# A change to a kernel

A Trainium2 kernel in Tile. Each change is traced through the code before it is run; then its result is given, and at the end why.

## The inputs

From the reference program:

~~~python
D_MODEL = 1024
BATCH = 1
SEQ = 512
DEPTH = 2
CTX_LEN = 256
GRID_W = 64
ROPE_THETA = 10000.0
NORM_EPS = 1e-6
QBLOCK = 128
HEAD_DIM = 64
GROUP_W = D_MODEL // 4
MIX_W = 4 * GROUP_W
A_HEADS = GROUP_W // HEAD_DIM
A_KV_HEADS = A_HEADS // 2
SSM_HEAD_DIM = 64
SSM_HEADS = GROUP_W // SSM_HEAD_DIM
SSM_STATE = 128
SSM_GROUPS = 2
SSM_CONV = 3
SSM_CHUNK = 64
SSM_CONV_CH = GROUP_W + 2 * SSM_GROUPS * SSM_STATE
C_HEADS = GROUP_W // HEAD_DIM
C_KV_HEADS = C_HEADS // 2
WINDOW = 128
MLA_HEADS = 4
MLA_V_DIM = GROUP_W // MLA_HEADS
MLA_NOPE = 64
MLA_ROPE = 32
MLA_Q_RANK = 192
MLA_KV_RANK = 128
D_FF = 2816
FFN_CONV = 3
A_COLS = (A_HEADS + 2 * A_KV_HEADS) * HEAD_DIM
B_COLS = GROUP_W + SSM_CONV_CH + 2 * SSM_HEADS
C_COLS = (C_HEADS + 2 * C_KV_HEADS) * HEAD_DIM
D_COLS = MLA_Q_RANK + MLA_KV_RANK + MLA_ROPE
IN_COLS = A_COLS + B_COLS + C_COLS + D_COLS
IN_SPLITS = [A_COLS, A_COLS + B_COLS, A_COLS + B_COLS + C_COLS]
~~~

The reference program's inputs, by name, type and shape:

~~~text
x: float32 [1, 512, 1024]
c: float32 [1, 1024]
ctx: float32 [1, 256, 1024]
c_ctx: float32 [1024]
norm1_w: float32 [2, 1024]
w_mod: float32 [2, 1024, 6144]
b_mod: float32 [2, 6144]
w_in: float32 [2, 1024, 2408]
attn_q_norm: float32 [2, 64]
attn_k_norm: float32 [2, 64]
ssm_conv_w: float32 [2, 768, 3]
ssm_conv_b: float32 [2, 768]
ssm_dt_bias: float32 [2, 2, 4]
ssm_a_log: float32 [2, 2, 4]
ssm_d: float32 [2, 4]
ssm_norm_w: float32 [2, 256]
win_sink: float32 [2, 4]
mla_q_norm: float32 [2, 192]
mla_w_uq: float32 [2, 192, 384]
mla_kv_norm: float32 [2, 128]
mla_w_ukv: float32 [2, 128, 512]
w_out: float32 [2, 1024, 1024]
norm2_w: float32 [2, 1024]
ffn_w_up: float32 [2, 1024, 5632]
ffn_conv_w: float32 [2, 2816, 3]
ffn_conv_b: float32 [2, 2816]
ffn_w_down: float32 [2, 2816, 1024]
final_norm_w: float32 [1024]
~~~

## The kernel

This version passes the check below. Parts that the changes do not touch are left out, as marked.

~~~python
from contextlib import ExitStack
import numpy as np
import concourse.bass as bass
import concourse.tile as tile
from concourse import mybir
from concourse._compat import with_exitstack
F32 = mybir.dt.float32
F32R = mybir.dt.float32r
BF16 = mybir.dt.bfloat16
I32 = mybir.dt.int32
AF = mybir.ActivationFunctionType
ALU = mybir.AluOpType
AX = mybir.AxisListType
D = 1024
SEQ = 512
CTX = 256
TOK = SEQ + CTX
DEPTH = 2
KD = D // 128
D_FF = 2816
NJ = D_FF // 128
HD = 64
GRID_W = 64
THETA = 10000.0
EPS = 1e-6
NEG = -1e30
QS = HD ** -0.5
DS = 96 ** -0.5
GROUPS = (2, 4, 6, 8, 10, 12, 14, 16, 19)
LOOK = 3
AHEAD = 10
NA, NC, NS = 0, 0, 12
WY = 4
WA, WC, WM, WD = 0.3, 0.3, 1.3, 1.0
N_S3 = 41
N_W4 = 16
N_TINY = 27
SD = (1, 3)
E4 = True
STEP = 256
NP1 = 4
WP = 0.6
WQ, DQ = 0, 0
V0, V1, HC = 3, 0, 12
TK = 2
POOLK = (1, 3, 5, 7)
UPS = [(j, i) for j in range(NJ) for i in (1, 0)]
LASTM = 4
HA, HB = 0, 2
H2 = [(slice(0, 256), 0), (slice(256, SEQ), 0)]
LAT = slice(0, SEQ)
CT = slice(SEQ, TOK)
SEG = [LAT, CT]
SEGW = [SEQ, CTX]
LC = [(LAT, 0), (CT, 1)]
PARTS = [
    ("n1", 8), ("n2", 8), ("bmod", 48), ("qn", 1), ("kn", 1), ("scw", 18), ("scb", 6), ("snw", 2),
    ("sd", 2), ("mqn", 2), ("mkn", 1), ("fcw", 66), ("fcb", 22), ("sink", 4), ("dtb", 8), ("alog", 8),
]
POFF = {}
# ... lines 61 to 64 left out
NPAR = _o
CONSTS = [("ident", 128), ("ones", 128), ("sel", 2), ("fnw", 8), ("cosA", 512), ("sinA", 512), ("cosM", 512),
          ("sinM", 512), ("uf", 128), ("ub", 128), ("bones", 128)]
N_CON0 = 266
COFF = {}
_o = 0
for _n, _w in CONSTS:
    COFF[_n] = (_o, _w)
    _o += _w
NCON = _o
SWAP16 = [(i + 16) % 32 for i in range(32)]
SWAP8 = [(i // 16) * 16 + (i + 8) % 16 for i in range(32)]
T_AQ, T_AK, T_CQ, T_CK, T_Z, T_X, T_B, T_C, T_DQ, T_DX, T_DKV = 0, 2, 3, 5, 6, 8, 10, 12, 14, 15, 16
NT_IN = 17
@with_exitstack
def trunk(ctx: ExitStack, tc: tile.TileContext, a, out):
    nc = tc.nc
    pe, act, dve, pool = nc.tensor, nc.scalar, nc.vector, nc.gpsimd
    P1 = ctx.enter_context(tc.tile_pool(name="keep", bufs=1))
    PW = ctx.enter_context(tc.tile_pool(name="work", bufs=2))
    PX = ctx.enter_context(tc.tile_pool(name="spill", bufs=1, space=bass.MemoryType.DRAM))
    xd = PX.tile([128, KD, TOK], F32, name="xd")
    PS = ctx.enter_context(tc.tile_pool(name="ps", bufs=2, space=bass.MemoryType.PSUM))
    def b2(name):
        return PS.tile([128, 1024], F32, tag="b2", name=name, bufs=2)
    def b1(name):
        return PS.tile([128, 512], F32, tag="b1", name=name, bufs=4)
    def acc(name, segs):
        return [b1(name)[:, 0:SEGW[s]] for s in segs]
    def acc2(name, segs):
        t = b2(name)
        return [t[:, SEG[s]] for s in segs]
    def s3(name, dt=F32, shape=(TOK,)):
        n = int(np.prod(shape))
        t = PW.tile([128, TOK], dt, tag="s3", name=name, bufs=N_S3)[:, :n]
        if len(shape) == 2:
            t = t.rearrange("p (a b) -> p a b", b=shape[1])
        elif len(shape) == 3:
            t = t.rearrange("p (a b c) -> p a b c", b=shape[1], c=shape[2])
        return t
    def w4(name, shape=(1024,), dt=F32R):
        n = int(np.prod(shape))
        t = PW.tile([128, 1024], dt, tag="w4", name=name, bufs=N_W4)[:, :n]
        if len(shape) == 2:
            t = t.rearrange("p (a b) -> p a b", b=shape[1])
        elif len(shape) == 3:
            t = t.rearrange("p (a b c) -> p a b c", b=shape[1], c=shape[2])
        return t
    def tiny(name, w=48):
        return PW.tile([128, 48], F32, tag="tiny", name=name, bufs=N_TINY)[:, :w]
    def mm(out, lhsT, rhs, start, stop, **kw):
        pe.matmul(out, lhsT, rhs, start=start, stop=stop, **kw)
    def split(hi, lo, src):
        act.copy(hi, src)
        dve.tensor_tensor(lo, src, hi.bitcast(F32), op=ALU.subtract)
    def psplit(hi, lo, src):
        act.copy(hi, src)
        pool.tensor_tensor(lo, src, hi.bitcast(F32), op=ALU.subtract)
    def run(*streams):
        live = [[g, w, 0.0] for g, w in streams]
        while live:
            s = min(live, key=lambda e: e[2])
            try:
                next(s[0])
                s[2] += 1.0 / s[1]
            except StopIteration:
                live.remove(s)
    def waits(n):
        for _ in range(n):
            yield
    def chain(*gens):
        for g in gens:
            yield from g
    x = []
    def get_x(src, sl=slice(0, TOK), new=True):
        if new:
            x[:] = [s3(f"x{m}") for m in range(KD)]
        for m in range(KD):
            nc.sync.dma_start(x[m][:, sl], src[:, m, sl])
    cT = P1.tile([128, KD, 2], F32, tag="cT", name="cT")
    con = P1.tile([128, NCON], F32, tag="con", name="con")
    par = [P1.tile([128, NPAR], F32, tag=f"par{l}", name=f"par{l}") for l in range(DEPTH)]
    cb = P1.tile([128, 3, 128], BF16, tag="cb", name="cb")
    nc.sync.dma_start(cT, a["cT"])
    nc.sync.dma_start(par[0], a["par"][0])
    nc.sync.dma_start(con[:, :N_CON0], a["con"][:, :N_CON0])
    def C(n):
        o, w = COFF[n]
        return con[:, o:o + w]
    def par_at(l, n, i=0, w=1):
        o, _ = POFF[n]
        return par[l][:, o + i:o + i + w]
    ident, ones, bones = C("ident"), C("ones"), C("bones")
    cact = P1.tile([128, KD, 32], F32, tag="cact", name="cact")
    dve.memset(cact, 0.0)
    act.activation(cact[:, :, 0:2], cT, AF.Silu)
    mod = [P1.tile([128, 2, 48], F32, tag=f"mod{l}", name=f"mod{l}") for l in range(DEPTH)]
    def mod_chunks(l, chs):
        for ch in chs:
            ps = b1("psm")
            for c in range(2):
                for q in range(2):
                    wm = w4("wm", (4, 256), F32)
                    nc.sync.dma_start(wm, a["wmod"][l, 2 * ch + c, q])
                    for g in range(4):
                        mm(ps[32 * g:32 * g + 32, 256 * c:256 * c + 256], cact[:, 4 * q + g, :], wm[:, g, :], q == 0, q == 1,
                           tile_position=(0, 32 * g))
                yield
            row = s3("mrow", F32, (512,))
            act.copy(row, ps)
            for i in range(4):
                mm(ps[:, 2 * i:2 * i + 2], row[:, 128 * i:128 * i + 128], C("sel"), True, True)
            dve.tensor_tensor(
                mod[l][:, :, 4 * ch:4 * ch + 4], ps[:, 0:8].rearrange("p (i t) -> p t i", t=2),
                par_at(l, "bmod", 4 * ch, 4).unsqueeze(1).to_broadcast([128, 2, 4]), op=ALU.add)
            yield
    def mod_pool(l, chs):
        for hc in [2 * ch + c for ch in chs for c in range(2)]:
            accs = s3("macc", F32, (2, 256))
            for q in range(2):
                wm = w4("wm", (4, 256), F32)
                nc.sync.dma_start(wm, a["wmod"][l, hc, q])
                for g in range(4):
                    first = q == 0 and g == 0
# ... lines 189 to 195 left out
            for t in range(2):
                for i in range(2):
                    mm(ps[:, 2 * t + i:2 * t + i + 1], accs[:, t, 128 * i:128 * i + 128], ones[:, 0:1], True, True)
            dve.tensor_tensor(
                mod[l][:, :, 2 * hc:2 * hc + 2], ps[:, 0:4].rearrange("p (t i) -> p t i", i=2),
                par_at(l, "bmod", 2 * hc, 2).unsqueeze(1).to_broadcast([128, 2, 2]), op=ALU.add)
            yield
    def load_w(src, n=KD * 128):
        raw = w4("raw", (1024,), F32)[:, :n]
        nc.sync.dma_start(raw, src)
        hl = (w4("whi")[:, :n], w4("wlo")[:, :n])
        split(*hl, raw)
        return hl
# ... lines 209 to 223 left out
    def rstd_cols(ps, n, w):
        y = tiny("ny", w)
        for _ in rstd_steps(ps, n, w, y):
            pass
        return y
    def bcast(cols, segs, tiles, heads=1):
        for s, ps in zip(segs, tiles):
            for i in range(SEGW[s] // 128):
                for e in range(heads):
                    j = (SEG[s].start // 128 + i) * heads + e
                    n = 128 // heads
                    src, dst = cols[:, j:j + 1].to_broadcast([128, n]), ps[n * e:n * e + n, 128 * i:128 * i + 128]
                    if heads == 1:
                        pe.transpose(dst, src, ident)
                    else:
                        mm(dst, src, ident, True, True, tile_position=(0, n * e))
        return tiles
    def tok_sums(ps, sqs, segs, rhs, w=1):
        for s in segs:
            for j in range(SEG[s].start // 128, SEG[s].stop // 128):
                for i, (sq, r) in enumerate(sqs):
                    mm(ps[:, w * j:w * j + w], sq[:r, 128 * j:128 * j + 128], rhs[:r, :], i == 0, i == len(sqs) - 1)
    class Norm:
        def __init__(self, parts, mods=None, srcs=()):
            self.parts, self.mods, self.srcs, self.ps, self.hls = parts, mods, srcs, None, None
            self.sq, self.hi, self.lo, self.t, self.gens = {}, [], [], {}, []
        def prefetch(self):
            self.hls = [load_w(src) for src in self.srcs]
        def start(self, i, wait=0):
            self.gens.append(self.stats(i, wait))
        def tick(self, n=1):
            for _ in range(n):
                if self.gens and next(self.gens[0], self) is self:
                    self.gens.pop(0)
        def drain(self):
            while self.gens:
                self.tick()
        def square(self, m, sl, eng):
            n = m if m in (0, 7) else 9
            if n == 9:
                sq = s3("sq")
            else:
                if n not in self.sq:
                    self.sq[n] = s3(f"sq{n}")
                sq = self.sq[n]
            act.activation(sq[:, sl], x[m][:, sl], AF.Square)
            if n == 9:
                eng.tensor_tensor(self.sq[0][:, sl], self.sq[0][:, sl], sq[:, sl], op=ALU.add)
# ... lines 272 to 288 left out
        def scales(self, half):
            l, wname, isc, _ = self.mods
            if half == 0:
                self.sct = tiny("msc", 16).rearrange("p (s k) -> p s k", k=8)
            b = 4 * half
            dve.scalar_tensor_tensor(self.sct[:, :, b:b + 4], mod[l][:, :, isc * 8 + b:isc * 8 + b + 4], 1.0,
                                     par_at(l, wname, b, 4).unsqueeze(1).to_broadcast([128, 2, 4]),
                                     op0=ALU.add, op1=ALU.mult)
        def first(self, i, k):
            sl, s = self.parts[i]
            if i == 0 and k % 4 == 0:
                self.scales(k // 4)
            t = s3("ht")[:, :sl.stop - sl.start]
            dve.scalar_tensor_tensor(t, x[k][:, sl], self.sct[:, s, k:k + 1], self.ps[:, sl], op0=ALU.mult, op1=ALU.mult)
            self.t[i, k] = t
# ... lines 304 to 323 left out
    def first_item(norm, tiles, halfway=None):
        def load():
            if norm.hls is None:
                norm.prefetch()
            return norm.hls
# ... lines 329 to 373 left out
        return load, begin, 4
    def gemm(items):
        posts = []
        def step():
            for g in list(posts):
                if next(g, posts) is posts:
                    posts.remove(g)
        w = items[0][0]()
        for i, (_, begin, *late) in enumerate(items):
            late = late[0] if late else 0
            quanta, post = begin(w)
            for q, _ in enumerate(quanta):
                if q == late and i + 1 < len(items):
                    w = items[i + 1][0]()
                step()
                yield
            if next(post, posts) is not posts:
                posts.append(post)
        while posts:
            step()
            yield
# ... lines 395 to 408 left out
    def mixers(l, norm, halfway, mods):
# ... lines 410 to 413 left out
        QW = TOK if wc else SEQ
        def in_tile(t, segs, post, mw=128):
            def begin(hl):
                take, rest = post()
                return dense(take, hl, h, segs, mw, STEP), rest
            return (lambda: load_w(a["win"][l, t]), begin)
        def rope(dst, src, cos, sin, mask, rows=slice(0, 128)):
            sh = s3("rsh")
            dve.stream_shuffle(sh[rows, LAT], src[rows, LAT], mask)
            dve.tensor_tensor(dst[rows, LAT], src[rows, LAT], cos[rows], op=ALU.mult)
            pool.tensor_tensor(sh[rows, LAT], sh[rows, LAT], sin[rows], op=ALU.mult)
            dve.tensor_tensor(dst[rows, LAT], dst[rows, LAT], sh[rows, LAT], op=ALU.add)
        class Half:
            def __init__(self, prep, score, todo, vhl, yf, hh, tok0, sink, ctxq):
                self.__dict__.update(locals())
# ... lines 429 to 481 left out
        def values(hf):
            yp = b1("psy")
            vhl = hf.vhl()
            def pr(i, kt, c0, c1):
                if hf.ctxq:
                    return hf.pb[:, i, kt, c0:c1]
                return hf.pa[i][:, kt, c0:c1] if kt < 4 else hf.pb[:, i, kt - 4, c0:c1]
# ... lines 489 to 495 left out
            t = PW.tile([64, 256], F32, tag="yt", name="yt", bufs=1)
            act.copy(t, yp[64:128, 0:256])
            dve.tensor_tensor(hf.yf()[64 * hf.hh:64 * hf.hh + 64, hf.tok0:hf.tok0 + 256], yp[0:64, 0:256], t, op=ALU.add)
        def attention(halves):
            units = []
            for hf in halves:
                units += [(hf, 0)] if hf.ctxq else [(hf, 0), (hf, 1)]
            got = {}
            n = len(units)
            for i in range(n + LOOK + 1):
                for j in range(i, min(n, i + AHEAD + 1)):
                    units[j][0].prep()
                if i < n:
                    got[i] = scores(*units[i])
                j = i - LOOK - 1
                if j >= 0 and (j + 1 == n or units[j + 1][1] == 0):
                    values(units[j][0])
                j = i - LOOK
                if 0 <= j < n:
                    turn(*units[j], got.pop(j))
                yield
        ALL6 = [(j, j, 0, 256) for j in range(6)]
        CTX2 = [(0, 4, 0, 256), (1, 5, 0, 256)]
        def once(f):
            box = []
            def g():
                if not box:
                    box.append(f())
                return box[0]
            return g
        def gqa(q, k, vt, sinkp, banded, ys):
            kmap = [(0, 256, 0), (512, 256, 256), (256, 256, 512)] if banded else [(0, TOK, 0)]
            cpos = 256 if banded else 512
# ... lines 529 to 532 left out
                def get_kv(r0=r0, kv=kv):
                    kh, kl = s3("kh", F32R), s3("kl", F32R)
                    for s0, n, d0 in kmap:
                        for r in (slice(0, 64), slice(64, 128)):
                            act.copy(kh[r, d0:d0 + n], k[r0, s0:s0 + n])
                        for r in (slice(0, 64), slice(64, 128)):
                            pool.tensor_tensor(kl[r, d0:d0 + n], k[r0, s0:s0 + n], kh[r0, d0:d0 + n].bitcast(F32),
                                              op=ALU.subtract)
                    vhl = s3("vhl", F32R, (6, 128))
                    psplit(vhl[:, :, 0:64], vhl[:, :, 64:128], vt[:, :, 64 * kv:64 * kv + 64])
                    ys.append(s3("yf"))
                    return kh, kl, vhl, ys[-1]
# ... lines 545 to 549 left out
                    def get_q(kv=kv, rh=rh, rl=rl):
                        qh = s3("qh", F32R)
                        act.copy(qh[rh, :QW], q[kv][rh, :QW])
                        pool.tensor_tensor(qh[rl, :QW], q[kv][rh, :QW], qh[rh, :QW].bitcast(F32), op=ALU.subtract)
                        return qh
                    get_q = once(get_q)
                    def prep(get_kv=get_kv, get_q=get_q):
                        get_kv()
                        get_q()
                    def sink(hd=hd):
                        return None if sinkp is None else (sinkp[0][:, hd:hd + 1], sinkp[1][:, hd:hd + 1])
                    def sc_mm(ps, q0, c0, w, masks=(), get_kv=get_kv, get_q=get_q, rh=rh):
                        kh, kl = get_kv()[:2]
                        qh = get_q()
                        qs = slice(q0, q0 + 128)
                        for o in range(0, w, 512):
                            n = min(512, w - o)
                            mm(ps[:, o:o + n], qh[:, qs], kh[:, c0 + o:c0 + o + n], True, False)
                            ms = [m for m in masks if o <= m[1] < o + n]
                            mm(ps[:, o:o + n], qh[rh, qs], kl[rh, c0 + o:c0 + o + n], False, not ms)
                            for i, (mi, mo) in enumerate(ms):
                                mm(ps[:, mo:mo + 128], cb[:, 0, :], cb[:, mi, :], False, i == len(ms) - 1)
                    def vhl(get_kv=get_kv):
                        return get_kv()[2]
                    def yf(get_kv=get_kv):
                        return get_kv()[3]
# ... lines 576 to 600 left out
                        def score(ps, qi, sc_mm=sc_mm):
                            sc_mm(ps, 512 + 128 * qi, cpos, CTX)
# ... lines 603 to 607 left out
            def post():
                sq, qw = s3("sq"), s3("qw")
                def take(s, p):
                    act.activation(sq[:, SEG[s]], p, AF.Square)
                    act.activation(qw[:, SEG[s]], p, AF.Copy, scale=w)
                return take, rest(sq, qw)
            def rest(sq, qw):
                pn = b1("psn")
                tok_sums(pn, [(sq, 128)], segs, bones[:, 0:128:64], 2)
                y = rstd_cols(pn, HD, 12 if len(segs) > 1 else 8)
                rope(dst, qw, C("cosA"), C("sinA"), SWAP16)
                yield
                yield
                rs = bcast(y, segs, acc2("psr", segs), 2)
                dve.tensor_tensor(dst[:, LAT], dst[:, LAT], rs[0], op=ALU.mult)
                if len(segs) > 1:
                    dve.tensor_tensor(dst[:, CT], qw[:, CT], rs[1], op=ALU.mult)
                yield
# ... lines 626 to 633 left out
        def v_item(j, box=[]):
            def load():
                if j == 0:
                    vta.append(s3("vta", F32, (6, 128)))
                    vtc.append(s3("vtc", F32, (6, 128)))
                    box[:] = [(k0, k1, load_w(a["wv"][l][:, 264 * k0:264 * k1], (k1 - k0) * 264))
                              for k0, k1 in ((0, 3), (3, 6), (6, 8))]
            def begin(_):
                pv = b1("psv")
                sl = slice(128 * j, 128 * j + 128)
                def quanta():
                    for k0, k1, hl in box:
                        for k in range(k0, k1):
                            wsl = slice((k - k0) * 264, (k - k0) * 264 + 264)
                            for jj, (hh, wi) in enumerate(((h[0], 0), (h[1], 0), (h[0], 1))):
                                mm(pv[:, 0:264], hh[k][:, sl], hl[wi][:, wsl], k == 0 and jj == 0,
                                   k == KD - 1 and jj == 2)
                        yield
                def post():
                    act.copy(vta[0][:, j, :], pv[:, 0:128])
                    act.copy(vtc[0][:, j, :], pv[:, 128:256])
                    dve.tensor_copy(dtr[:, j, :], pv[:, 256:264])
                    yield
# ... lines 657 to 659 left out
        def c_post(sc, segs, box):
            def post():
                dst = s3("cqk")
                box.append(dst)
                qw = s3("qw", F32, (SEQ,))
                def take(s, p):
                    act.activation(dst[:, CT] if s else qw, p, AF.Copy, scale=sc)
                return take, rest(dst, qw)
            def rest(dst, qw):
                rope(dst, qw, C("cosA"), C("sinA"), SWAP16)
                yield
            return post
# ... lines 672 to 674 left out
        def d_post(box, segs, r, then=None):
            def post():
                box.append(s3("dlow"))
                t = box[-1]
                def take(s, p):
                    act.copy(t[0:r, SEG[s]], p[0:r])
                return take, then() if then else iter(())
            return post
        def norm_split(srcs, n, segs, res):
            W = TOK if len(segs) > 1 else SEQ
# ... lines 685 to 704 left out
        def q_then():
            mqn = tiny("mqn", 2)
            dve.tensor_scalar(mqn, par_at(l, "mqn", 0, 2), DS, None, op0=ALU.mult)
            kr.append(s3("kr"))
            rr = slice(64, 96)
            rope(kr[0], dq[1], C("cosM"), C("sinM"), SWAP8, rr)
            act.copy(kr[0][rr, CT], dq[1][rr, CT])
            yield from norm_split([(dq[0], 128, mqn[:, 0:1]), (dq[1], 64, mqn[0:64, 1:2])], 192, qsegs, d_low)
        ckv = []
        def kv_then():
            yield from norm_split([(dkv[0], 128, par_at(l, "mkn"))], 128, both, ckv)
        d_items = [in_tile(T_DQ, qsegs, d_post(dq, qsegs, 128)), in_tile(T_DX, both, d_post(dq, both, 96, q_then), 96),
                   in_tile(T_DKV, both, d_post(dkv, both, 128, kv_then))]
        zs, xbc = [], []
        hw = tiny("hw", 24)
        dve.tensor_scalar(hw, par_at(l, "scw", 0, 24), 0.5, None, op0=ALU.mult)
        def x_post(i, segs):
            W = TOK if len(segs) > 1 else SEQ
            def post():
                c = s3("cv")
                def take(s, p):
                    b, e, w = SEG[s].start, SEG[s].stop, SEGW[s]
                    act.activation(c[:, b:e], p, AF.Identity, bias=hw[:, 18 + i:19 + i], scale=hw[:, 3 * i + 1:3 * i + 2])
                    dve.scalar_tensor_tensor(c[:, b + 1:e], p[:, 0:w - 1], hw[:, 3 * i:3 * i + 1], c[:, b + 1:e],
                                             op0=ALU.mult, op1=ALU.add)
                    dve.scalar_tensor_tensor(c[:, b:e - 1], p[:, 1:w], hw[:, 3 * i + 2:3 * i + 3], c[:, b:e - 1],
                                             op0=ALU.mult, op1=ALU.add)
                return take, rest(c)
            def rest(c):
                dst, th = s3(f"xbc{i}"), s3("th")
                xbc.append(dst)
                act.activation(th[:, :W], c[:, :W], AF.Tanh)
                dve.scalar_tensor_tensor(dst[:, :W], th[:, :W], 1.0, c[:, :W], op0=ALU.add, op1=ALU.mult)
                yield
            return post
        def z_post():
            zs.append(s3("zs"))
            zh, th = s3("zh"), s3("th")
            def take(s, p):
                act.activation(th[:, SEG[s]], p, AF.Tanh, scale=0.5)
                act.activation(zh[:, SEG[s]], p, AF.Copy, scale=0.5)
            return take, z_rest(zh, th)
        def z_rest(zh, th):
            dve.scalar_tensor_tensor(zs[-1][:, :QW], th[:, :QW], 1.0, zh[:, :QW], op0=ALU.add, op1=ALU.mult)
            yield
        b_items = []
        for i in range(6):
            segs = both if i < 4 else qsegs
            b_items.append(in_tile(T_X + i, segs, x_post(i, segs)))
        b_items += [in_tile(T_Z + i, qsegs, z_post) for i in range(2)]
        y_b = []
        def c8(t):
            return t.rearrange("p (c e) -> p c e", e=8)
        def dch(t):
            return t.rearrange("p (d c h) -> p d c h", d=2, c=6)
        def cdh(t):
            return t.rearrange("p (c d h) -> p d c h", c=6, d=2)
        def col(t, d, c):
            return t[:, 24 * d + 4 * c:24 * d + 4 * c + 4]
        def scan():
            xs, bm, cm = xbc[0:2], xbc[2:4], xbc[4:6]
            v, e_, s_, r_, s2 = (tiny(n) for n in ("dtv", "dte", "dts", "dtp", "dt2"))
            dve.tensor_tensor(c8(v), dtr, par_at(l, "dtb", 0, 8).unsqueeze(1).to_broadcast([128, 6, 8]), op=ALU.add)
            act.activation(e_, v, AF.Abs)
            act.activation(e_, e_, AF.Exp, scale=-1.0)
            dve.tensor_scalar(s_, e_, 2.0, None, op0=ALU.add)
            dve.reciprocal(s_, s_)
            dve.tensor_tensor(s_, s_, e_, op=ALU.mult)
            dve.tensor_tensor(s2, s_, s_, op=ALU.mult)
            dve.tensor_scalar(r_, s2, 1.0 / 17, None, op0=ALU.mult)
            for n in (15, 13, 11, 9, 7, 5, 3):
                dve.scalar_tensor_tensor(r_, r_, 1.0 / n, s2, op0=ALU.add, op1=ALU.mult)
            dve.scalar_tensor_tensor(r_, r_, 1.0, s_, op0=ALU.add, op1=ALU.mult)
            dve.tensor_scalar(v, v, 0.0, None, op0=ALU.max)
            dt, an, dta = tiny("dt"), tiny("an", 8), tiny("dta")
            dve.scalar_tensor_tensor(dt, r_, 2.0, v, op0=ALU.mult, op1=ALU.add)
            act.activation(an, par_at(l, "alog", 0, 8), AF.Exp)
            dve.scalar_tensor_tensor(c8(dta), c8(dt), -1.0, an.unsqueeze(1).to_broadcast([128, 6, 8]),
                                     op0=ALU.mult, op1=ALU.mult)
            cs, tot, wd, dec, dtd = (tiny(n) for n in ("cs", "tot", "wd", "dec", "dtd"))
            ps = b1("pscs")
            for d in range(2):
                mm(ps[:, 24 * d:24 * d + 24], C("uf" if d == 0 else "ub"), c8(dta)[:, :, 4 * d:4 * d + 4], True, True)
            mm(ps[:, 48:96], ones, dta, True, True)
            act.copy(cs, ps[:, 0:48])
            act.copy(dch(tot), cdh(ps[:, 48:96]))
            act.activation(dec, tot, AF.Exp)
            dve.tensor_tensor(tot, tot, cs, op=ALU.subtract)
            act.activation(wd, tot, AF.Exp)
            act.copy(dch(dtd), cdh(dt))
            dve.tensor_tensor(wd, wd, dtd, op=ALU.mult)
            yield
            order = [4, 5, 0, 1, 2, 3]
            seqs = ([4, 5, 0, 1, 2, 3], [5, 4, 3, 2, 1, 0])
            xtk = [s3("xtk", F32, (3, 256)) for _ in range(2)]
            btk = [s3("btk", F32, (3, 256)) for _ in range(2)]
            hin = [s3("hin", F32, (3, 256)) for _ in range(4)]
            def xt(c):
                return xtk[c // 3][:, c % 3, :]
            def bt(c):
                return btk[c // 3][:, c % 3, :]
            def hs(c, d):
                return hin[2 * d + c // 3][:, c % 3, :]
            for c in (4, 5, 0, 3, 1, 2):
                sl = slice(128 * c, 128 * c + 128)
                pt = b1("pxb")
                for i, src in enumerate(xs + bm):
                    pe.transpose(pt[:, 128 * i:128 * i + 128], src[:, sl], ident)
                act.copy(xt(c), pt[:, 0:256])
                act.copy(bt(c), pt[:, 256:512])
                yield
            def heads(t):
                return t.rearrange("p (h q) -> p h q", q=64)
            def wide(t):
                return t.unsqueeze(2).to_broadcast([128, 4, 64])
            def pass_on(i):
                xw = s3("xw", F32, (2, 256))
                for d in range(2):
                    c, nx = seqs[d][i], seqs[d][i + 1]
                    pool.tensor_tensor(heads(xw[:, d]), heads(xt(c)), wide(col(wd, d, c)), op=ALU.mult)
                    ps = b1("pstt")
                    for g in range(2):
                        mm(ps[:, 128 * g:128 * g + 128], bt(c)[:, 128 * g:128 * g + 128], xw[:, d, 128 * g:128 * g + 128],
                           True, True)
                    if i == 0:
                        act.copy(hs(nx, d), ps[:, 0:256])
                    else:
                        pool.tensor_tensor(heads(hs(nx, d)), heads(hs(c, d)), wide(col(dec, d, c)), op=ALU.mult)
                        dve.tensor_tensor(hs(nx, d), hs(nx, d), ps[:, 0:256], op=ALU.add)
            y_b.extend(xs)
            def decays(c):
                if E4:
                    ce, ee = w4("ec", (2, 512), F32), w4("e", (2, 4, 128), F32)
                    ecs, es = [ce[:, 0], ce[:, 1]], [ee[:, 0], ee[:, 1]]
                else:
                    ecs, es = [s3("ec", F32, (512,)) for _ in range(2)], [s3("e", F32, (4, 128)) for _ in range(2)]
                for d in range(2):
                    ps = b1("pscr")
                    for hd in range(4):
                        pe.transpose(ps[:, 128 * hd:128 * hd + 128], col(cs, d, c)[:, hd:hd + 1].to_broadcast([128, 128]),
                                     ident)
                    act.activation(ecs[d], ps, AF.Exp)
                    for hd in range(4):
                        act.activation(es[d][:, hd, :], ps[:, 128 * hd:128 * hd + 128], AF.Relu, scale=-1.0,
                                       bias=col(cs, d, c)[:, hd:hd + 1])
                if E4:
                    act.activation(ee, ee, AF.Exp, scale=-1.0)
                else:
                    for e in es:
                        act.activation(e, e, AF.Exp, scale=-1.0)
                return ecs, es
            def groups(t):
                return t.rearrange("p (g l) -> p g l", l=128).unsqueeze(2).to_broadcast([128, 2, 2, 128])
            def weights(c, ecs, es):
                sl = slice(128 * c, 128 * c + 128)
                psg = b1("psg")
                for g in range(2):
                    mm(psg[:, 128 * g:128 * g + 128], bm[g][:, sl], cm[g][:, sl], True, True)
                gm = s3("gm", F32, (2, 256))
                for d in range(2):
                    tri = C("uf" if d == 0 else "ub").unsqueeze(1).to_broadcast([128, 2, 128])
                    dve.tensor_tensor(gm[:, d].rearrange("p (g l) -> p g l", l=128),
                                      psg[:, 0:256].rearrange("p (g l) -> p g l", l=128), tri, op=ALU.mult)
                    e4 = es[d].rearrange("p (g h) l -> p g h l", h=2)
                    dve.tensor_tensor(e4, e4, groups(gm[:, d]), op=ALU.mult)
                    for g in range(2):
                        e3 = ecs[d][:, 256 * g:256 * g + 256].rearrange("p (h q) -> p h q", q=128)
                        eng = dve if d else pool
                        eng.tensor_tensor(e3, e3, cm[g][:, sl].unsqueeze(1).to_broadcast([128, 2, 128]), op=ALU.mult)
            def outputs(c, ecs, es):
                sl = slice(128 * c, 128 * c + 128)
                yp = [b1("psyb") for _ in range(2)]
                xd_ = s3("xdt", F32, (2, 256))
                for d in range(2):
                    pool.tensor_tensor(heads(xd_[:, d]), heads(xt(c)), wide(col(dtd, d, c)), op=ALU.mult)
                for hd in range(4):
                    r = 64 * (hd % 2)
                    o = yp[hd // 2][r:r + 64, 0:128]
                    offs = [d for d in range(2) if c != (4, 5)[d]]
                    for i, d in enumerate(offs):
                        mm(o, hs(c, d)[:, 64 * hd:64 * hd + 64], ecs[d][:, 128 * hd:128 * hd + 128], i == 0,
                           False, tile_position=(0, r))
                    for d in range(2):
                        mm(o, xd_[:, d, 64 * hd:64 * hd + 64], es[d][:, hd, :], not offs and d == 0, d == 1,
                           tile_position=(0, r))
                for t in range(2):
                    dve.scalar_tensor_tensor(y_b[t][:, sl], xs[t][:, sl], par_at(l, "sd", t), yp[t][:, 0:128],
                                             op0=ALU.mult, op1=ALU.add)
            seq = order if wc else order[2:]
            got = {}
            for i in range(5):
                pass_on(i)
                yield
                if i in SD:
                    got[SD.index(i)] = decays(seq[SD.index(i)])
                    yield
            for i in range(len(seq) + 2):
                if i < len(seq):
                    if i not in got:
                        got[i] = decays(seq[i])
                        yield
                if 0 <= i - 1 < len(seq):
                    weights(seq[i - 1], *got[i - 1])
                    yield
                if i >= 2:
                    outputs(seq[i - 2], *got.pop(i - 2))
                    yield
            sqs = []
            for t in range(2):
                dve.tensor_tensor(y_b[t][:, :QW], y_b[t][:, :QW], zs[t][:, :QW], op=ALU.mult)
                sq = s3("sq")
                act.activation(sq[:, :QW], y_b[t][:, :QW], AF.Square)
                sqs.append((sq, 128))
                yield
            yield
            pn = b1("psn")
            tok_sums(pn, sqs, qsegs, ones[:, 0:1])
            yield
            y = tiny("ny", QW // 128)
            for i, _ in enumerate(rstd_steps(pn, 256, QW // 128, y)):
                if i % 4 == 3:
                    yield
            yield
            rs = bcast(y, qsegs, acc("psr", qsegs))
            yield
            for t in range(2):
                for s, r in zip(qsegs, rs):
                    dve.scalar_tensor_tensor(y_b[t][:, SEG[s]], y_b[t][:, SEG[s]], par_at(l, "snw", t), r, op0=ALU.mult,
                                             op1=ALU.mult)
            yield
        y_d = []
        mla_halves = []
        def mla_prologue():
            wq = [w4("wq", (2, 512)) for _ in range(2)]
            for i, (r, nm) in enumerate(((128, "wuqa"), (64, "wuqb"))):
                wr = w4("raw", (1024,), F32)
                nc.sync.dma_start(wr[:r, :384], a[nm][l])
                split(wq[0][:r, i, :384], wq[1][:r, i, :384], wr[:r, :384])
            wr = w4("raw", (1024,), F32)
            nc.sync.dma_start(wr[:, :512], a["wukv"][l])
            wk = w4("wk", (2, 512))
            split(wk[:, 0], wk[:, 1], wr[:, :512])
# ... lines 947 to 949 left out
            for j in range(6):
                ps = b1("psv")
                sl = slice(128 * j, 128 * j + 128)
                for jj, (hh, wi) in enumerate(((ckh, 0), (ckl, 0), (ckh, 1))):
                    mm(ps[:, 0:256], hh[:, sl], wk[:, wi, 256:512], jj == 0, jj == 2)
                for hd in range(4):
                    split(vd[hd][:, j, 0:64], vd[hd][:, j, 64:128], ps[:, 64 * hd:64 * hd + 64])
                yield
            def up_q(t):
                ps = acc("psq", qsegs)
                for i, r in ((0, 128), (1, 64)):
                    for jj, (wi, lo) in enumerate(((0, 0), (0, 1), (1, 0))):
                        for s, p in zip(qsegs, ps):
                            mm(p, wq[wi][:r, i, 128 * t:128 * t + 128], cqs[i][lo][:r, SEG[s]], i == 0 and jj == 0,
                               i == 1 and jj == 2)
                return ps
# ... lines 966 to 971 left out
            yield
            halves = mla_halves
            for pr in range(2):
                def get_pair(pr=pr):
                    qps = up_q(pr)
                    r = []
                    for hh in range(2):
# ... lines 979 to 981 left out
                        for s, p in zip(qsegs, qps):
                            split(qh_[0:64, SEG[s]], ql_[0:64, SEG[s]], p[rh])
                        q4 = qr[32 * hd:32 * hd + 32, :QW]
                        act.copy(qh_[64:96, :QW], q4)
                        dve.tensor_tensor(ql_[64:96, :QW], q4, qh_[64:96, :QW].bitcast(F32), op=ALU.subtract)
                        r.append([qh_, ql_])
                    kps = acc("psk", both)
                    for jj, (wi, hh) in enumerate(((0, ckh), (0, ckl), (1, ckh))):
                        for s, p in zip(both, kps):
                            mm(p, wk[:, wi, 128 * pr:128 * pr + 128], hh[:, SEG[s]], jj == 0, jj == 2)
# ... lines 992 to 1001 left out
                for hh in range(2):
                    hd = 2 * pr + hh
                    def sc_mm(ps, q0, segs, get_pair=get_pair, hh=hh):
                        qh_, ql_, kh_, kl_ = get_pair()[0][hh]
                        qs = slice(q0, q0 + 128)
                        for jj, (q_, k_) in enumerate(((qh_, kh_), (ql_, kh_), (qh_, kl_))):
                            for o, sl in segs:
                                mm(ps[:, o:o + sl.stop - sl.start], q_[0:96, qs], k_[0:96, sl], jj == 0, jj == 2)
                    def yf(get_pair=get_pair):
                        return get_pair()[1]
                    def vhl(hd=hd):
                        return vd[hd]
                    def no_sink():
                        return None
                    for hb in range(2):
                        def score(ps, qi, hb=hb, sc_mm=sc_mm):
                            sc_mm(ps, 256 * hb + 128 * qi, ((0, LAT), (512, CT)))
                            return TOK, 0
                        halves.append(Half(get_pair, score, ALL6, vhl, yf, hh, 256 * hb, no_sink, False))
                    if wc:
                        def score(ps, qi, sc_mm=sc_mm):
                            sc_mm(ps, 512 + 128 * qi, ((0, CT),))
                        halves.append(Half(get_pair, score, CTX2, vhl, yf, hh, SEQ, no_sink, True))
            yield
        nsink = tiny("nsink", 4)
        dve.tensor_scalar(nsink, par_at(l, "sink", 0, 4), -1.0, None, op0=ALU.mult)
        y_a, y_c = [], []
        run((gemm(a_items + v_items), 1.0))
        def some_mods(n):
            for _ in range(min(n, len(mods))):
                i, hc = mods.pop(0)
                yield from mod_chunks(i, [hc])
        run((gqa(aq, ak, vta[0], None, False, y_a), 1.0), (gemm(c_items), 0.3), (some_mods(NA), WA))
        run((gqa(cq, ck[0], vtc[0], (par_at(l, "sink", 0, 4), nsink), True, y_c), 1.0),
            (gemm(d_items + b_items), 1.5), (some_mods(NC), WC))
        yhi, ylo = [], []
        def y_split(ys):
            for y in ys:
                yhi.append(s3("yhi", F32R))
                ylo.append(s3("ylo", F32R))
                psplit(yhi[-1][:, :QW], ylo[-1][:, :QW], y[:, :QW])
                yield
        def late():
            yield from waits(WY)
            yield from y_split(y_a + y_b + y_c)
        run((chain(scan(), late()), 1.0), (chain(some_mods(NS), mla_prologue(), attention(mla_halves)), WM))
        for y in y_d:
            yhi.append(s3("yhi", F32R))
            ylo.append(s3("ylo", F32R))
            split(yhi[-1][:, :QW], ylo[-1][:, :QW], y[:, :QW])
        get_x(a["xT"] if l == 0 else xd, slice(0, QW))
        norm2 = Norm(LC if wc else H2, (l, "n2", 4, 3), [a["wup"][l, j, i] for j, i in UPS[:3]])
        def out_tile(m, hl, sl, s, tick=False):
            ps = b1("pso")[:, :sl.stop - sl.start]
            for k in range(KD):
                if tick:
                    norm2.tick()
                for j, (wi, hh) in enumerate(((0, yhi), (0, ylo), (1, yhi))):
                    mm(ps, hl[wi][:, k * 128:k * 128 + 128], hh[k][:, sl], k == 0 and j == 0, k == KD - 1 and j == 2)
            dve.scalar_tensor_tensor(x[m][:, sl], ps, mod[l][:, s, 16 + m:17 + m], x[m][:, sl], op0=ALU.mult, op1=ALU.add)
            norm2.square(m, sl, pool)
        hls = {}
        def get_hl(m):
            if m < KD and m not in hls:
                hls[m] = load_w(a["wout"][l, m])
# ... lines 1067 to 1071 left out
        for m in range(LASTM, KD):
            get_hl(m)
        for i, (sl, s) in enumerate(norm2.parts):
            for m in range(LASTM, KD):
                out_tile(m, hls[m], sl, s, i > 0)
# ... lines 1077 to 1081 left out
    def ffn(l, norm, nxt, pool_chs):
        wc = l < DEPTH - 1
        segs = [0, 1] if wc else [0]
        W = TOK if wc else SEQ
        h = (norm.hi, norm.lo)
        def down(us, hls, last):
            for ss in ([[p] for p in nxt.parts] if last else [LC[:len(segs)]]):
                for m in range(KD):
                    if last:
# ... lines 1091 to 1093 left out
                    if last:
                        nxt.tick(TK)
                    for i, u in enumerate(us):
                        for j, (wi, ui) in enumerate(((0, 0), (0, 1), (1, 0))):
                            for (sl, _), p in zip(ss, ps):
                                mm(p, hls[i][wi][:, 128 * m:128 * m + 128], u[ui][:, sl], i == 0 and j == 0,
                                   i == len(us) - 1 and j == 2)
                    for (sl, s), p in zip(ss, ps):
                        dve.scalar_tensor_tensor(x[m][:, sl], p, mod[l][:, s, 40 + m:41 + m], x[m][:, sl],
# ... lines 1103 to 1108 left out
                if last and ss[0][0].start == 0:
                    nxt.start(0, 2)
        us, cs, hls = [], {}, {}
        def gate(j):
            def post():
                c = s3("fc")
                cs[j] = c
                def take(s, p):
                    b, e, w = SEG[s].start, SEG[s].stop, SEGW[s]
                    act.activation(c[:, b:e], p, AF.Identity, bias=par_at(l, "fcb", j),
                                   scale=par_at(l, "fcw", 3 * j + 1))
                    dve.scalar_tensor_tensor(c[:, b + 1:e], p[:, 0:w - 1], par_at(l, "fcw", 3 * j), c[:, b + 1:e],
                                             op0=ALU.mult, op1=ALU.add)
                    dve.scalar_tensor_tensor(c[:, b:e - 1], p[:, 1:w], par_at(l, "fcw", 3 * j + 2), c[:, b:e - 1],
                                             op0=ALU.mult, op1=ALU.add)
                return take, rest(c)
            def rest(c):
                act.activation(c[:, :W], c[:, :W], AF.Silu)
                yield
            return post
        def up(j):
            def post():
                def take(s, p):
                    c = cs[j][:, SEG[s]]
                    dve.tensor_tensor(c, c, p, op=ALU.mult)
                return take, rest()
            def rest():
                c = cs.pop(j)
                u = (s3("uhi", F32R), s3("ulo", F32R))
                split(u[0][:, :W], u[1][:, :W], c[:, :W])
                us.append(u)
                yield
            return post
        def up_item(j, i, post):
            def begin(hl):
                take, rest = post()
                return dense(take, hl, h, segs), rest
            return (lambda: load_w(a["wup"][l, j, i])), begin
        def down_item(j0, j1):
            def load():
                return [load_w(a["wdn"][l, j]) for j in range(j0, j1)]
            def begin(hls):
                return down(us[j0:j1], hls, j1 == NJ), iter(())
            return load, begin
        def post_of(j, i):
            return gate(j) if i else up(j)
# ... lines 1155 to 1163 left out
    def first_srcs(l):
        return [a["win"][l, t] for t in (T_AQ, T_AQ + 1, T_AK)]
    norm = Norm(LC, (0, "n1", 1, 0), first_srcs(0))
    chunks = mod_chunks(0, (2, 0, 3, 1))
    def one(n=1):
        for _ in range(3 * n):
            next(chunks)
    def ctx_sq():
        for m in range(KD):
            norm.square(m, CT, dve)
# ... lines 1174 to 1202 left out
    def halfway(k):
        if k == HA:
            for _ in range(3):
                next(chunks)
        if k == HB:
            for _ in chunks:
                pass
            for t, src in ((con[:, N_CON0:], a["con"][:, N_CON0:]), (cb, a["cb"]), (par[1], a["par"][1])):
                t0 = t[:, 0, 0:1] if t is cb else t[:, 0:1]
                dve.tensor_copy(t0, mod[0][:, 0, HC:HC + 1])
                nc.sync.dma_start(t, src)
# ... lines 1214 to 1234 left out
def _tables(n, rot_dim):
    rows = n // GRID_W
    row = np.repeat(np.arange(rows, dtype=np.float32), GRID_W)
    col = np.tile(np.arange(GRID_W, dtype=np.float32), rows)
    half = rot_dim // 2
    inv = np.power(np.float32(THETA), -np.arange(0, half, 2, dtype=np.float32) / np.float32(half)).astype(np.float32)
    ar, ac = row[:, None] * inv[None, :], col[:, None] * inv[None, :]
    ang = np.concatenate([ar, ar, ac, ac], axis=-1).astype(np.float32)
    q = rot_dim // 4
    sign = np.where((np.arange(rot_dim) // q) % 2 == 0, -1.0, 1.0).astype(np.float32)
    return np.cos(ang).T.astype(np.float32), (np.sin(ang) * sign).T.astype(np.float32)
def _layout(inp):
# ... lines 1247 to 1249 left out
    L = DEPTH
    def kt(w):
        return w.reshape(L, w.shape[1] // 128, 128, w.shape[2])
# ... lines 1253 to 1273 left out
    def put(n, arr):
        b, wd = POFF[n]
        p[:, :, b:b + wd] = arr
    def cols_(arr):
        return arr.reshape(L, -1, 128).transpose(0, 2, 1)
# ... lines 1279 to 1281 left out
    put("qn", np.tile(g["attn_q_norm"], (1, 2))[..., None])
    put("kn", np.tile(g["attn_k_norm"], (1, 2))[..., None])
# ... lines 1284 to 1298 left out
    def putc(n, arr):
        b, wd = COFF[n]
        c[:, b:b + wd] = arr
    ca, sa = _tables(SEQ, HD)
    cm, sm = _tables(SEQ, 32)
    putc("cosA", np.tile(ca, (2, 1)))
    putc("sinA", np.tile(sa, (2, 1)))
    putc("cosM", np.tile(cm, (4, 1)))
    putc("sinM", np.tile(sm, (4, 1)))
# ... lines 1308 to 1327 left out
def kernel(**inputs):
# ... lines 1329 to 1333 left out
    for n, v in lay.items():
        arrays[f"in_{n}_dram"] = v
        a[n] = nc.dram_tensor(f"in_{n}_dram", v.shape, mybir.dt.from_np(v.dtype), kind="ExternalInput").ap()
    out = nc.dram_tensor("out_0_dram", (KD, 128, SEQ), F32, kind="ExternalOutput").ap()
# ... lines 1338 to 1343 left out
~~~

## The check

Each version is built for the chip and then run in the instruction-level simulator with its race detector on. The run must end, and the outputs must be finite and agree with the reference within bounds. A version can fail by a data race, a semaphore race, a deadlock, NaN or inf, wrong values, a read of memory that it has not written, or a refusal by the build. The simulator fills memory that was never written with NaN and refuses most reads of bytes that still belong to an earlier tile. Tile gives a tile its slot at its first write; tiles of one tag take their slots in the order in which the code first writes them, while other ready work may be reordered; a deadlock over slots is found when the kernel is built. The race detector takes semaphore waits and drains, with what follows from them, as order. Queue order serves between TensorE's matmuls and transposes, except in the row-tile case below; on another engine it does not order a compute instruction's write after an earlier compute instruction's read, whatever the distance. It also counts as data races, when nothing orders them, two engines on one PSUM bank and 32-partition quadrant, reads included; two matmuls from different row tiles of one tiling mode into one bank and quadrant; and two Pool instructions in which different Q7 cores both read or both write the same 16 partitions, the cores being counted from each operand's start partition. A wait on an engine's compute instruction covers its earlier compute instructions. Most reads of SBUF or PSUM bytes last written under another tensor's name are refused, padding included.

## Change 1, to the kernel above

~~~diff
--- before.py
+++ after.py
@@ -31,15 +31,16 @@
 AHEAD = 10
 NA, NC, NS = 0, 0, 12
 WY = 4
-WA, WC, WM, WD = 0.3, 0.3, 1.3, 1.0
+NB, WB, WL = 4, 1.0, 1.0
+WA, WC, WM, WD = 0.3, 0.3, 1.0, 1.0
 N_S3 = 41
 N_W4 = 16
 N_TINY = 27
 SD = (1, 3)
-E4 = True
+E4 = False
 STEP = 256
-NP1 = 4
-WP = 0.6
+NP1 = 8
+WP = 0.3
 WQ, DQ = 0, 0
 V0, V1, HC = 3, 0, 12
 TK = 2
@@ -761,8 +762,8 @@
             return t.rearrange("p (c d h) -> p d c h", c=6, d=2)
         def col(t, d, c):
             return t[:, 24 * d + 4 * c:24 * d + 4 * c + 4]
-        def scan():
-            xs, bm, cm = xbc[0:2], xbc[2:4], xbc[4:6]
+        cs, tot, wd, dec, dtd = (tiny(n) for n in ("cs", "tot", "wd", "dec", "dtd"))
+        def scan_head():
             v, e_, s_, r_, s2 = (tiny(n) for n in ("dtv", "dte", "dts", "dtp", "dt2"))
             dve.tensor_tensor(c8(v), dtr, par_at(l, "dtb", 0, 8).unsqueeze(1).to_broadcast([128, 6, 8]), op=ALU.add)
             act.activation(e_, v, AF.Abs)
@@ -781,7 +782,7 @@
             act.activation(an, par_at(l, "alog", 0, 8), AF.Exp)
             dve.scalar_tensor_tensor(c8(dta), c8(dt), -1.0, an.unsqueeze(1).to_broadcast([128, 6, 8]),
                                      op0=ALU.mult, op1=ALU.mult)
-            cs, tot, wd, dec, dtd = (tiny(n) for n in ("cs", "tot", "wd", "dec", "dtd"))
+            yield
             ps = b1("pscs")
             for d in range(2):
                 mm(ps[:, 24 * d:24 * d + 24], C("uf" if d == 0 else "ub"), c8(dta)[:, :, 4 * d:4 * d + 4], True, True)
@@ -794,6 +795,10 @@
             act.copy(dch(dtd), cdh(dt))
             dve.tensor_tensor(wd, wd, dtd, op=ALU.mult)
             yield
+        def scan():
+            while len(xbc) < 4:
+                yield
+            xs, bm = xbc[0:2], xbc[2:4]
             order = [4, 5, 0, 1, 2, 3]
             seqs = ([4, 5, 0, 1, 2, 3], [5, 4, 3, 2, 1, 0])
             xtk = [s3("xtk", F32, (3, 256)) for _ in range(2)]
@@ -858,6 +863,7 @@
             def weights(c, ecs, es):
                 sl = slice(128 * c, 128 * c + 128)
                 psg = b1("psg")
+                cm = xbc[4:6]
                 for g in range(2):
                     mm(psg[:, 128 * g:128 * g + 128], bm[g][:, sl], cm[g][:, sl], True, True)
                 gm = s3("gm", F32, (2, 256))
@@ -898,6 +904,8 @@
                 if i in SD:
                     got[SD.index(i)] = decays(seq[SD.index(i)])
                     yield
+            while len(xbc) < 6:
+                yield
             for i in range(len(seq) + 2):
                 if i < len(seq):
                     if i not in got:
@@ -909,6 +917,9 @@
                 if i >= 2:
                     outputs(seq[i - 2], *got.pop(i - 2))
                     yield
+            while len(zs) < 2:
+                yield
+            yield
             sqs = []
             for t in range(2):
                 dve.tensor_tensor(y_b[t][:, :QW], y_b[t][:, :QW], zs[t][:, :QW], op=ALU.mult)
@@ -1033,7 +1044,7 @@
                 yield from mod_chunks(i, [hc])
         run((gqa(aq, ak, vta[0], None, False, y_a), 1.0), (gemm(c_items), 0.3), (some_mods(NA), WA))
         run((gqa(cq, ck[0], vtc[0], (par_at(l, "sink", 0, 4), nsink), True, y_c), 1.0),
-            (gemm(d_items + b_items), 1.5), (some_mods(NC), WC))
+            (chain(scan_head(), gemm(b_items[:NB])), WB))
         yhi, ylo = [], []
         def y_split(ys):
             for y in ys:
@@ -1044,7 +1055,11 @@
         def late():
             yield from waits(WY)
             yield from y_split(y_a + y_b + y_c)
-        run((chain(scan(), late()), 1.0), (chain(some_mods(NS), mla_prologue(), attention(mla_halves)), WM))
+        def latent():
+            yield from gemm(b_items[NB:6] + d_items + b_items[6:])
+            yield from mla_prologue()
+            yield from attention(mla_halves)
+        run((chain(scan(), late()), 1.0), (latent(), WL), (some_mods(NS), WM))
         for y in y_d:
             yhi.append(s3("yhi", F32R))
             ylo.append(s3("ylo", F32R))
~~~

### Trace

1. The diff in order:
   - Constants: NB, WB and WL are new, WM becomes 1.0, E4 becomes False, NP1 becomes 8 and WP 0.3. N_S3 = 41, N_W4 = 16 and N_TINY = 27 stay.
   - `cs, tot, wd, dec, dtd` move out of `scan` (tag tiny). `scan_head` takes over the dt work, with one added `yield` before `pscs` (tag b1).
   - `scan` waits until `xbc` holds 4, takes `cm` later from `xbc[4:6]`, then waits for 6 entries and for `zs`.
   - Run 2 (C attention) now carries `scan_head` and `gemm(b_items[:NB])`. The other seven gemm items (b4, b5, three d, two z) move into `latent`, beside `scan` in run 3. Mods become a third stream.

2. Moved names. `dtr` is written by `dve.tensor_copy(dtr[:, j, :], pv[:, 256:264])` in the v items. `run((gemm(a_items + v_items), 1.0))` finishes before run 2, so `scan_head` reads written bytes. `cs`, `wd`, `dec` and `dtd` are closures of `mixers`, and their first writes are in `scan_head`, which run 2 exhausts before run 3 begins. Tile semaphores order the engines. Closed.

3. Are `xbc` indices right? x_post appends in `rest`, so entries come in item order. `gemm` ends with `while posts: step()`, so run 2 leaves exactly 4 entries: x0, x1, B0, B1. `xs, bm = xbc[0:2], xbc[2:4]` is right. `weights` runs after `while len(xbc) < 6`, so `cm` has both C tiles. `rest` appends and writes `dst` in the same generator step, so no reader precedes the writer in code order.

4. `zs` is different: `z_post` appends at begin, but `zs[-1]` is written in `z_rest`. When z1 begins, z0's rest may still be pending and would use `zs[-1]`, the new tile. `gemm` does `next(post, posts)` at the end of item z0, before `begin` of z1, and z_rest writes before its yield, so z0 is correct. For z1, `len(zs) < 2` ends at its begin, before its write. Only one extra `yield` follows. Whether the read at `y_b * zs[1]` could come first depends on how far `scan` is then; a possible fault, left for ranking.

5. `decays` with E4 False: `[s3("ec", F32, (512,)) for _ in range(2)], [s3("e", F32, (4, 128)) for _ in range(2)]`, so each call takes 4 tiles of tag s3 and none of w4. Operands are fp32 SBUF tiles of 512 elements in a 768-wide slot, and `es[d][:, hd, :]` and `rearrange("p (g h) l ...")` fit shape (4, 128). Legal.

6. Who holds s3 slots in run 3? `h` is the normalised input, indexed `hh[k][:, sl]` over 8 k and hi/lo, so 16 tiles. Their allocation lines are left out, but they cannot be elsewhere: s3 is 41 × 3072 = 125952 bytes, w4 is 16 × 4096 = 65536, and `con` is 2698 × 4 = 10792, making 202280 of about 208 KiB (212992); another 16 × 3072 = 49152 does not fit. Tag w4 has 16 slots in all, which `load_w` also needs. So `h` is 16 s3 tiles. Before the change, all in-projections ended in run 2 and `h` was released before `scan`. Now items d and z read `h` in run 3.

7. The others held through run 3: `ys.append(s3("yf"))` runs once per kv head, 2 for `y_a` and 2 for `y_c`, all read only in `late`. That makes 20 with `h`. `xbc[0:4]` makes 24; `xtk` 2, `btk` 2 and `hin` 4 make 32.

8. Stepping `scan` by hand: steps 1 to 6 are the transposes, 7 is pass_on(0), 8 pass_on(1), 9 decays for SD 1, 10 pass_on(2), 11 pass_on(3), 12 decays for SD 3, 13 pass_on(4). All four `hin` tiles have been first written by pass_on(2): nx is 5/4, then 0/3, then 1/2. After step 9, 36 are held; after step 12, 40, and `got` keeps all 8 decay tiles until `weights`, which lies past `while len(xbc) < 6`. `btk` is last read in pass_on(4), for chunks 2 and 1.

9. Where is `latent` by then? `dense` is left out, so its quanta per item are unknown; both cases are followed.
   - Slow gemm: b5 finishes after scan step 13. `scan` idles with `h` 16, y 4, `xbc` 5 (b4 included), `xtk` 2, `hin` 4, decays 8 = 39. Item b5 then writes `cv` (40) and `th` (41), and `dst` must be written by `dve.scalar_tensor_tensor(dst[:, :W], th[:, :W], 1.0, c[:, :W], ...)` while `c` and `th` are its inputs. That is the 42nd tile.
   - Faster gemm: b5 finishes before step 12 but d and z items remain. Held before the second decays: 16 + 4 + 6 + 2 + 2 + 4 + 4 = 38; four more make 42.
   - Between the two, b5 ending around step 12 or 13: `xw` of pass_on(4) comes on top of 40 plus xbc4, again 42.

10. Could some tile be released early? `y_a` and `y_c` are read only by `y_split` after `scan`; the decay tiles are read by `weights` and `outputs`, which follow `cm`; `h` is read by d and z items, placed after b5 in `gemm(b_items[NB:6] + d_items + b_items[6:])`. None can end without code that comes later. Only a gemm of one or so quanta per item would have finished with `h` by step 12, and then `dlow` 3, `ckv`, `zs` 2 and the MLA tiles take the slots instead.

11. What would a shortage do? First writes of one tag keep code order, so `dst` (or `e`) waits for a slot whose release depends on readers that themselves follow that write: `weights` needs `xbc[5]`, and the later writes of the tag queue behind. That is a cycle over slots, found at build.

12. The rest, briefly. Tiny: 13 in `scan_head`, of which `cs`, `wd`, `dec`, `dtd` live on beside attention's, whose count is partly left out; undecided. PSUM: b1 tiles take one bank each and b2 tiles two, and they stay within their tags; the Trainium skill's bank collision rule is kept by Tile's ordering between engines. No new raw waits exist.

13. Weighing: the s3 count of 42 against 41 comes up for every plausible pacing, on layer 0 already, and precedes any execution. The `zs` timing of step 4 and the tiny count are only possible. The forecast is a slot deadlock when the kernel is built.

Verdict before the run: it deadlocks (chance of passing: 10 in 100).

### Result

The version deadlocked.

~~~text
DeadlockException: Deadlock detected!
Tile e_3691 (needed by I-3699, InstActivation from kernel.py::853) is waiting for a slot of tag 's3' of pool 'work' (bufs=41); all of that tag's slots are held by dlow_3408, dlow_3595, e_3380, e_3381, e_3538, e_3539, ec_3379, ec_3536, ec_3689, hhi0_275, hhi1_276, hhi2_277, hhi3_278, hhi4_279, hhi5_280, hhi6_281, hhi7_282, hin_3035, hin_3036, hin_3037, hin_3038, hlo0_283, hlo1_284, hlo2_285, hlo3_286, hlo4_287, hlo5_288, hlo6_289, hlo7_290, xbc0_2244, xbc1_2480, xbc2_2701, xbc3_2930, xbc4_3212, xbc5_3404, xtk_3031, xtk_3032, yf_1905, yf_1929, yf_942, yf_958.
Tile psm_3760 (needed by I-3763, InstMatmult from kernel.py::117) is waiting for a slot of tag 'b1' of pool 'ps' (bufs=4); all of that tag's slots are held by pscr_3693, pscr_3703, psg_3735, psm_3627.
Tile wm_4227 (needed by I-4228, InstDMACopy from kernel.py::169) is waiting for a slot of tag 'w4' of pool 'work' (bufs=16); all of that tag's slots are held by whi_3623, whi_3833, whi_4094, wlo_3624, wlo_3834, wlo_4095, wm_3761, wm_3767, wm_3865, wm_3871, wm_3980, wm_3986, wm_4024, wm_4030, wm_4166, wm_4172.
If the tiles on a line above must be live at the same time, raise bufs= for their tag or give some of them another tag.
  line 1353, in kernel: with tile.TileContext(nc, schedule_with_timeline_sim=True) as tc:
~~~

## Why change 1 failed

Another version passed the same check. Against the failing version:

~~~diff
--- before.py
+++ after.py
@@ -37,7 +37,7 @@
 N_W4 = 16
 N_TINY = 27
 SD = (1, 3)
-E4 = False
+E4 = True
 STEP = 256
 NP1 = 8
 WP = 0.3
@@ -85,6 +85,7 @@
     PW = ctx.enter_context(tc.tile_pool(name="work", bufs=2))
     PX = ctx.enter_context(tc.tile_pool(name="spill", bufs=1, space=bass.MemoryType.DRAM))
     xd = PX.tile([128, KD, TOK], F32, name="xd")
+    yd = PX.tile([128, DEPTH, 4, TOK], F32, name="yd")
     PS = ctx.enter_context(tc.tile_pool(name="ps", bufs=2, space=bass.MemoryType.PSUM))
     def b2(name):
         return PS.tile([128, 1024], F32, tag="b2", name=name, bufs=2)
@@ -1043,22 +1044,30 @@
                 i, hc = mods.pop(0)
                 yield from mod_chunks(i, [hc])
         run((gqa(aq, ak, vta[0], None, False, y_a), 1.0), (gemm(c_items), 0.3), (some_mods(NA), WA))
+        yhi, ylo = [], []
+        def spill(ys, o):
+            for i, y in enumerate(ys):
+                nc.sync.dma_start(yd[:, l, o + i, :QW], y[:, :QW])
+        spill(y_a, 0)
         run((gqa(cq, ck[0], vtc[0], (par_at(l, "sink", 0, 4), nsink), True, y_c), 1.0),
             (chain(scan_head(), gemm(b_items[:NB])), WB))
-        yhi, ylo = [], []
         def y_split(ys):
             for y in ys:
+                if isinstance(y, int):
+                    i, y = y, s3("ys")
+                    nc.sync.dma_start(y[:, :QW], yd[:, l, i, :QW])
                 yhi.append(s3("yhi", F32R))
                 ylo.append(s3("ylo", F32R))
                 psplit(yhi[-1][:, :QW], ylo[-1][:, :QW], y[:, :QW])
                 yield
         def late():
             yield from waits(WY)
-            yield from y_split(y_a + y_b + y_c)
+            yield from y_split([0, 1] + y_b + [2, 3])
         def latent():
             yield from gemm(b_items[NB:6] + d_items + b_items[6:])
             yield from mla_prologue()
             yield from attention(mla_halves)
+        spill(y_c, 2)
         run((chain(scan(), late()), 1.0), (latent(), WL), (some_mods(NS), WM))
         for y in y_d:
             yhi.append(s3("yhi", F32R))
~~~

Tag `s3` has 41 slots, and the message lists all 41 as held: 16 `hhi`/`hlo`, 6 `xbc`, 4 `yf`, 4 `hin`, 2 `xtk`, 2 `dlow`, 4 `e` and 3 `ec`.

The change moves `gemm(b_items[NB:6] + d_items + b_items[6:])` beside `scan()`, so the 16 `h` tiles stay live for later items. `E4 = False` takes four `s3` tiles per `decays` call.

`e_3691` belongs to the third call, in the main loop at `i` = 2, chunk 0. It can get a slot only when older tiles are released. The earlier `e` and `ec` tiles wait for `outputs`, whose `xd_ = s3("xdt", ...)` is first written later in the same tag; `h` waits for later gemm items, `yf` for `late()`. First writes of a tag keep code order, so this is a cycle. The `b1` and `w4` lines are likely consequences: `pscr_3693` is likely held for the stalled activation.

The repair is a cure by room. `E4 = True` puts the decays in `w4`, and `spill` with `yd` frees the four `yf` tiles until `y_split` reloads them. In the first passing kernel, `E4 = True` held and `gemm(d_items + b_items)` ended before `scan`. The deciding rule comes from the check's text, the count from the message.

On a chip. The build stops while the instructions are being ordered, so no program exists and nothing reaches a chip.

The trace in hindsight. Steps 5 to 7, with the cycle of step 11, decided it: `h` 16 and `yf` 4 are in the message.

Step 9 is false for the second decays: "four more make 42". Its 38 counts two `btk`, but chunks 3 to 5 are last read in `pass_on(2)`, so only one remains. The second call did get its slots (`e_3538`, `e_3539` are held); the third call stalled. The same `btk` tile makes step 8's 40 after step 12 one too many, since only one of the two is last read in `pass_on(4)`, and it makes step 9's "again 42" a 41. Step 8's 36 after step 9 is also one too many: the fourth `hin` tile is first written in `pass_on(2)`, at step 10. Step 9's slow branch, with `dst` of b5 as the 42nd tile, did not occur: `xbc5_3404` is held, so the need of `weights` for `xbc[5]` in step 11 was not part of the cycle.

Step 6 rested on allocation lines that are left out, and step 9 on `dense`, which is left out too. The passing version keeps the `zs` waits of step 4 and the tiny count, so both doubts close for the simulator.

To carry over. When a generator's work moves to run beside another and a flag shifts tiles into a shared tag, list every tile live across the overlap and recount at each later call, tile by tile, until the first release that needs no new slot.
